# A change to a kernel

A Trainium2 kernel in Tile. Each change is traced through the code before it is run; then its result is given, and at the end why.

## The inputs

From the reference program:

~~~python
D_MODEL = 1024
BATCH = 1
SEQ = 1024
DEPTH = 1
CHUNK = 64
PLE_DIM = 256
MIX_WIDTH = D_MODEL // 2
N_BRANCH = 3
A_HEAD_DIM = 64
A_HEADS = MIX_WIDTH // A_HEAD_DIM
A_LEFT_CHUNKS = 8
A_BAND = (A_LEFT_CHUNKS + 1) * CHUNK
REL_CLIP = 128
B_KERNEL = 31
C_HEAD_DIM = 128
C_HEADS = MIX_WIDTH // C_HEAD_DIM
C_CONV = 4
D_FF = 4 * D_MODEL
ALPHA = (2 * DEPTH) ** 0.25
BETA = (8 * DEPTH) ** -0.25
LN_EPS = 1e-5
RMS_EPS = 1e-6
NEG_INF = -1e30
IN_SIZES = ([MIX_WIDTH] * 3
            + [2 * MIX_WIDTH]
            + [MIX_WIDTH] * 4
            + [C_HEADS] * 2
            + [D_MODEL] * N_BRANCH)
IN_WIDTH = sum(IN_SIZES)
kernel_name = "hybrid_streaming_encoder_block"
_first_inputs = setup_inputs
_narrow_inputs = setup_inputs
~~~

The reference program's inputs, by name, type and shape:

~~~text
x: float32 [1, 1024, 1024]
p: float32 [1, 1, 1024, 256]
w_in: float32 [1, 1024, 7688]
rel_bias: float32 [1, 8, 257]
conv_w: float32 [1, 31, 512]
conv_bias: float32 [1, 512]
conv_ln_g: float32 [1, 512]
conv_ln_b: float32 [1, 512]
dn_conv_w: float32 [1, 4, 1536]
dn_a_log: float32 [1, 4]
dn_dt_bias: float32 [1, 4]
dn_norm_g: float32 [1, 128]
w_branch: float32 [1, 3, 512, 1024]
w_out: float32 [1, 1024, 1024]
ln1_g: float32 [1, 1024]
ln1_b: float32 [1, 1024]
w_up: float32 [1, 1024, 4096]
w_down: float32 [1, 4096, 1024]
w_pe_gate: float32 [1, 1024, 1024]
w_pe_proj: float32 [1, 256, 1024]
ln2_g: float32 [1, 1024]
ln2_b: float32 [1, 1024]
~~~

## The kernel

This version passes the check below. Parts that the changes do not touch are left out, as marked.

~~~python
import math
from contextlib import ExitStack
import concourse.bass as bass
import concourse.tile as tile
from concourse import mybir
from concourse.masks import make_identity
from concourse._compat import with_exitstack
F32 = mybir.dt.float32
F32R = mybir.dt.float32r
AF = mybir.ActivationFunctionType
ALU = mybir.AluOpType
AX = mybir.AxisListType
P = 128
T = 1024
D = 1024
NT = T // P
NK = D // P
MIX = 512
NH = 8
HD = 64
CH = 4
DFF = 4096
PLE = 256
KB = 31
KC = 4
ALPHA = 2.0 ** 0.25
# ... lines 27 to 30 left out
O_QA, O_KA, O_VA, O_UB = 0, 512, 1024, 1536
O_QC, O_KC, O_VC, O_ZC, O_BC = 2560, 3072, 3584, 4096, 4608
O_GATE = (4616, 5640, 6664)
def bc_last(ap, n):
    return bass.AP(tensor=ap.tensor, offset=ap.offset, ap=[list(a) for a in ap.ap] + [[0, n]])
# ... lines 36 to 42 left out
def hybrid_block(ctx, tc, x, xT, pT, w_in, relb, conv_w, conv_b, cln_g, cln_b, dnw, a_log, dt_bias,
# ... lines 44 to 46 left out
    V, S, G, PE, SY = nc.vector, nc.scalar, nc.gpsimd, nc.tensor, nc.sync
    cst = ctx.enter_context(tc.tile_pool(name="cst", bufs=1))
    wp = ctx.enter_context(tc.tile_pool(name="wp", bufs=1))
    gp = ctx.enter_context(tc.tile_pool(name="gp", bufs=1))
    mp = ctx.enter_context(tc.tile_pool(name="mp", bufs=1))
    scoped = [None]
    def phase(name):
        if scoped[0] is not None:
            scoped[0].close()
        st = ExitStack()
        pool = st.enter_context(tc.tile_pool(name=name, bufs=1))
        scoped[0] = st
        def alloc(shape, dt, tag, bufs, name):
            return pool.tile(shape, dt, tag=tag, bufs=bufs, name=name)
# ... lines 61 to 71 stand in the diff
    ident = cst.tile([P, P], F32, name="ident")
    make_identity(nc, ident)
    ones = cst.tile([P, P], F32, name="ones")
    V.memset(ones, 1.0)
    triU = cst.tile([P, P], F32, name="triU")
    G.affine_select(out=triU, in_=ones, pattern=[[1, P]], compare_op=ALU.is_ge, fill=0.0, base=0,
                    channel_multiplier=-1)
    nhalf = cst.tile([P, 64], F32, name="nhalf")
    V.memset(nhalf, -0.5)
    def cload(src, shape, name):
        t = cst.tile(shape, F32, name=name)
        SY.dma_start(t, src)
# ... lines 84 to 90 stand in the diff
        lo = wp.tile([P, width], F32R, tag=tag + "l", bufs=bufs[1], name=name + "l")
        return wsplit(src, raw, hi, lo, kt, cols)
    def wsplit(src, raw, hi, lo, kt, cols):
        n = kt * cols
        rv = raw[:, :n].rearrange("p (k c) -> p k c", k=kt)
        c0 = 0
        for s in (src if isinstance(src, list) else [src]):
            w = s.shape[-1]
            SY.dma_start(rv[:, :, c0:c0 + w], s)
            c0 += w
        S.activation(hi[:, :n], raw[:, :n], AF.Copy)
        split_lo(G, lo[:, :n], raw[:, :n], hi[:, :n])
        return (hi[:, :n].rearrange("p (k c) -> p k c", k=kt),
                lo[:, :n].rearrange("p (k c) -> p k c", k=kt))
    def fload(src, kt, cols, name):
# ... lines 106 to 147 stand in the diff
    dnw_s = cload(dnw, [P, 12, KC], "dnw_s")
    cw_s = cload(conv_w, [P, 4, KB], "cw_s")
    cb_s = cload(conv_b, [P, 4], "cb_s")
    cg_s = cload(cln_g, [P, 4], "cg_s")
    cbb_s = cload(cln_b, [P, 4], "cbb_s")
    ng_s = cload(norm_g.rearrange("a (p o) -> p (a o)", o=1), [P, 1], "ng_s")
# ... lines 154 to 159 stand in the diff
    nbmask = None
# ... lines 161 to 177 stand in the diff
            split_lo(V, vt[t // 2][:, t % 2, :, HD:P], pvv, hi)
            if g == 0:
                V.tensor_copy(ba[:, t, :], pv[:, 256:264])
        return vt
    def qk_proj(p):
# ... lines 183 to 197 stand in the diff
                S.activation(kh[e][b, sl], pk[a, :], AF.Copy)
                split_lo(V, kl[a, sl], pk[a, :], kh[e][a, sl])
        return qs, kh, kl
    def attn_scores(p, e, j, qs, kh, kl, nb):
        own = slice(0, 64) if e == 0 else slice(64, 128)
        res = []
        for b in (2 * j, 2 * j + 1):
            nk = P * min(b + 1, 5)
            k0 = P * max(0, b - 4)
            bo = 640 - nk
            cuts = [(0, nk)] if nk <= 512 else [(0, 320), (320, 640)]
            st = at([P, 640], F32, "st", 5, "st")
# ... lines 210 to 227 left out
    def attn_out(p, e, j, sts, vt, ya):
# ... lines 229 to 242 left out
        tiles = []
        for gr in groups:
            tp = bank("m", name="tp")
            for i, (kb, q) in enumerate(gr):
                st, kfirst = sts[q]
# ... lines 248 to 254 left out
            if len(tiles) == 1:
                po = bank("m", name="po")
# ... lines 257 to 259 left out
            while i < len(gr):
                kb, q = gr[i]
# ... lines 262 to 272 left out
    def attn_pair(p, qs, kh, kl, vt):
        ya = slot([P, T], name=f"ya{p}")
        prev = None
        for e in range(2):
# ... lines 277 to 282 left out
            for j in range(4):
                sts = attn_scores(p, e, j, qs, kh, kl, nb)
                if prev is not None:
                    attn_out(*prev)
                    yield
                prev = (p, e, j, sts, vt, ya)
        yield
        attn_out(*prev)
        SY.dma_start(ya_d[p], ya)
    vec = {}
    def dn_vectors():
        def vt(name):
# ... lines 295 to 303 stand in the diff
        V.tensor_tensor(e, u, e, ALU.max)
        S.activation(e, e, AF.Exp, scale=-1.0)
        V.tensor_scalar(w1, e, 1.0, None, ALU.add)
        S.activation(g, w1, AF.Ln)
        V.tensor_scalar(egc, w1, -1.0, None, ALU.add)
        V.tensor_tensor(e, e, egc, ALU.subtract)
        V.reciprocal(w1, w1)
        V.tensor_tensor(e, e, w1, ALU.mult)
        V.tensor_tensor(g, g, e, ALU.add)
# ... lines 313 to 315 left out
        V.tensor_scalar(adt[:, 0:4], adt[:, 0:4], -1.0, None, ALU.mult)
        V.tensor_tensor(g, g, bc_last(adt[:, 0:4], NT), ALU.mult)
        pg = bank("m", name="pg")
        gf = g.rearrange("p h c -> p (h c)")
        PE.matmul(pg[:, 0:32], lhsT=triU, rhs=gf, start=True, stop=True)
        PE.matmul(pg[:, 32:64], lhsT=ones, rhs=gf, start=True, stop=True)
        V.tensor_copy(gc.rearrange("p h c -> p (h c)"), pg[:, 0:32])
        V.tensor_tensor(edec.rearrange("p h c -> p (h c)"), pg[:, 32:64], gc.rearrange("p h c -> p (h c)"),
                        ALU.subtract)
# ... lines 325 to 339 stand in the diff
            V.tensor_scalar(acc, raw, cw[:, 3:4], None, ALU.mult)
            for s_ in (1, 2, 3):
                V.scalar_tensor_tensor(acc[:, s_:], raw[:, :T - s_], cw[:, 3 - s_:4 - s_], acc[:, s_:],
                                       ALU.mult, ALU.add)
            S.activation(acc, acc, AF.Silu)
            res.append(acc)
        return res
    def ch3(t):
        return t.rearrange("p (c i) -> p c i", i=P)
    def dn_s1(h, qkv):
        qT, kT, vT = qkv
        ssp = bank("m", name="ssp")
        for i in range(2):
            for hf in range(2):
                sq = dn([P, 512], F32, "sd", 6, "sq")
                S.activation(sq[:, :512], qkv[i][:, 512 * hf:512 * hf + 512], AF.Square)
                for c4 in range(4):
# ... lines 357 to 375 stand in the diff
            SY.dma_start(t[:, :512], rows_bcast(vd[r:r + 1, :], 512))
            return t[:, :512]
        blk_d = dr.tile([NT, 4, 32, 32], F32, name=f"blk{h}")
        inv_d = dr.tile([NT, 4, 32, 32], F32, name=f"inv{h}")
        LT = slot([P, T], name=f"LT{h}")
        aT = slot([P, T], name=f"aT{h}")
        for hf in range(2):
            sl = slice(512 * hf, 512 * hf + 512)
            V.tensor_tensor(kT[:, sl], kT[:, sl], bcast(1, hf), ALU.mult)
            bg = bcast(3, hf)
            DT = dn([P, 512], F32, "sd", 6, "DT")[:, :]
            for c4 in range(4):
                V.tensor_scalar(DT[:, c4 * P:(c4 + 1) * P], bg[:, c4 * P:(c4 + 1) * P],
                                vec["gc"][:, h, hf * 4 + c4:hf * 4 + c4 + 1], 0.0, ALU.subtract, ALU.min)
            S.activation(DT, DT, AF.Exp)
            G.affine_select(out=ch3(DT), in_=ch3(DT), pattern=[[0, 4], [1, P]], compare_op=ALU.is_ge,
                            fill=0.0, base=0, channel_multiplier=-1)
            kk = bank("m", name="kk")
            for c4 in range(4):
                cs = slice((hf * 4 + c4) * P, (hf * 4 + c4 + 1) * P)
                PE.matmul(kk[:, c4 * P:(c4 + 1) * P], lhsT=kT[:, cs], rhs=kT[:, cs], start=True, stop=True)
            V.tensor_tensor(LT[:, sl], kk, DT, ALU.mult)
            V.tensor_tensor(LT[:, sl], LT[:, sl], bcast(2, hf), ALU.mult)
            V.tensor_tensor(qT[:, sl], qT[:, sl], bcast(0, hf), ALU.mult)
            kq = bank("m", name="kq")
            for c4 in range(4):
                cs = slice((hf * 4 + c4) * P, (hf * 4 + c4 + 1) * P)
                PE.matmul(kq[:, c4 * P:(c4 + 1) * P], lhsT=kT[:, cs], rhs=qT[:, cs], start=True, stop=True)
            V.tensor_tensor(aT[:, sl], kq, DT, ALU.mult)
            S.activation(bg, bg, AF.Exp)
# ... lines 406 to 414 stand in the diff
        X = dn([P, T], F32, "X", 1, "X")
        tm = dn([P, 256], F32, "tm", 1, "tm")
        V.memset(X[:NB, :], 0.0)
        Xa = X[:NB, :]
        diag = bass.AP(tensor=Xa.tensor, offset=Xa.offset, ap=[list(Xa.ap[0]), [33, 32]])
        V.memset(diag, 1.0)
        X3 = X[:NB, :].rearrange("p (r c) -> p r c", c=32)
        for jj in range(31):
            nr, ncol = 31 - jj, jj + 1
            L = M[:NB, jj * 32 + jj + 1:jj * 32 + 32]
            R = X3[:, jj, 0:ncol]
            tv = tm[:NB, :nr * ncol].rearrange("p (r c) -> p r c", c=ncol)
# ... lines 427 to 450 stand in the diff
        for d in range(4):
# ... lines 452 to 458 stand in the diff
            px = bank("m", name="px")
            for c4 in range(4):
                c = hf * 4 + c4
                PE.matmul(px[:, c4 * P:(c4 + 1) * P], lhsT=LT[:, c * P:(c + 1) * P],
                          rhs=T3[:, c * P:(c + 1) * P], start=True, stop=True)
            pxv = ch3(px)
            V.tensor_copy(T4[32:64, cs, 0:32], pxv[32:64, :, 0:32])
            V.tensor_copy(T4[96:128, cs, 64:96], pxv[96:128, :, 64:96])
            py = bank("m", name="py")
# ... lines 468 to 476 left out
            for c4 in range(4):
                c = hf * 4 + c4
                PE.matmul(px[:, c4 * 64:(c4 + 1) * 64], lhsT=LT[0:64, c * P:(c + 1) * P],
                          rhs=T3[0:64, c * P:c * P + 64], start=True, stop=True)
            V.tensor_copy(T4[64:128, cs, 0:64], px.rearrange("p (c d) -> p c d", d=64)[64:128, 0:4, :])
            py = bank("m", name="py2")
            for c4 in range(4):
                c = hf * 4 + c4
                PE.matmul(py[0:64, c4 * 64:(c4 + 1) * 64], lhsT=T3[64:128, c * P:c * P + 64],
# ... lines 486 to 498 stand in the diff
        st = None
        for c in range(NT):
# ... lines 501 to 510 stand in the diff
            if c < NT - 1:
                PE.matmul(pss, lhsT=o["kdec"][:, cs], rhs=vn, start=True, stop=True)
                ns = mp.tile([P, P], F32, tag="S", bufs=3, name="S")
                if c == 0:
                    V.tensor_copy(ns, pss)
                else:
                    V.scalar_tensor_tensor(ns, st, vec["egl"][:, h, c:c + 1], pss, ALU.mult, ALU.add)
                st = ns
            PE.matmul(po, lhsT=o["aT"][:, cs], rhs=vn, start=(c == 0), stop=True)
# ... lines 520 to 522 left out
    def dn_out(h, O, ss):
# ... lines 524 to 526 left out
        for hf in range(2):
            sl = slice(512 * hf, 512 * hf + 512)
            c8 = slice(4 * hf, 4 * hf + 4)
            z = dn([P, 512], F32, "z", 1, "z")
            SY.dma_start(z, z_d[h][:, sl])
            V.tensor_tensor(ch3(O)[:, c8, :], ch3(O)[:, c8, :], bc_last(r[:, c8], P), ALU.mult)
            tp = bank("m", name="to")
            for c4 in range(4):
                c = hf * 4 + c4
# ... lines 536 to 580 stand in the diff
            for i in range(4):
                PE.transpose(tq[:, i * P:(i + 1) * P], nm[:, i * P:(i + 1) * P], ident)
            yb = ms([P, 512], F32, "yb", 2, "yb")
            for i in range(4):
                S.activation(yb[:, i * P:(i + 1) * P], tq[:, i * P:(i + 1) * P], AF.Silu,
# ... lines 586 to 596 stand in the diff
            lo = slot([P, T], F32R, name="yl")
            for hf in range(2):
                sl = slice(512 * hf, 512 * hf + 512)
                t = ms([P, 512], F32, "yld", 2, "yld")
                SY.dma_start(t[:, :512], dram[i][:, sl])
                S.activation(hi[:, sl], t[:, :512], AF.Copy)
                split_lo(V, lo[:, sl], t[:, :512], hi[:, sl])
            res.append((hi, lo))
# ... lines 605 to 658 stand in the diff
        if p == 2:
            vt0 = v_proj(1)
        for _ in attn_pair(p, *qk_proj(p), vt0):
            pass
    dn = phase("dn")
    def dn_a(h):
        return dn_s1(h, dn_proj(h))
    def dn_b(h, o):
        dn_s2(h, o)
        dn_out(h, *dn_scan(h, o))
    st = [None] * CH
    st[0] = dn_a(0)
    dn_inv(0, st[0])
    for h in range(1, CH):
# ... lines 673 to 688 stand in the diff
        return t
    eo = phase("eo")
# ... lines 691 to 716 stand in the diff
            tp = bank("pj", name="tx1")
            for i in range(4):
                d = 4 * q + i
                PE.transpose(tp[:, i * P:(i + 1) * P], x1[t][:, d * P:(d + 1) * P], ident)
            for i in range(4):
                mh, ml = mixs[4 * q + i]
                b_ = l1b[:, 4 * q + i:4 * q + i + 1]
                S.activation(mh[:, ts_], tp[:, i * P:(i + 1) * P], AF.Identity, bias=b_)
# ... lines 725 to 748 stand in the diff
                V.tensor_tensor(r, r, r, ALU.mult)
# ... lines 750 to 760 stand in the diff
                    V.tensor_tensor(x1[t][:, cs], x1[t][:, cs], pd, ALU.add)
    pf = phase("pf")
    pts = []
    for k in range(2):
        raw = pf([P, T], F32, "pr", 1, "pr")
        SY.dma_start(raw, pT[k * P:(k + 1) * P, :])
        hi = pf([P, T], F32R, "pth", 2, "pth")
        lo = pf([P, T], F32R, "ptl", 2, "ptl")
        S.activation(hi, raw, AF.Copy)
# ... lines 770 to 809 stand in the diff
    i = {k: np.asarray(v) for k, v in inputs.items()}
    rel = np.clip(np.arange(P)[:, None] + 512 - np.arange(640)[None, :], -128, 128) + 128
    a = dict(
        x=i["x"][0], xT=i["x"][0].T, pT=i["p"][0, 0].T, w_in=i["w_in"][0],
        relb=i["rel_bias"][0][:, rel],
        conv_w=i["conv_w"][0].reshape(KB, 4, P).transpose(2, 1, 0),
        conv_b=i["conv_bias"][0].reshape(4, P).T, cln_g=i["conv_ln_g"][0].reshape(4, P).T,
        cln_b=i["conv_ln_b"][0].reshape(4, P).T,
        dnw=i["dn_conv_w"][0].reshape(KC, 12, P).transpose(2, 1, 0),
        a_log=i["dn_a_log"], dt_bias=i["dn_dt_bias"], norm_g=i["dn_norm_g"],
        w_branch=i["w_branch"][0], w_out=i["w_out"][0], ln1_g=i["ln1_g"], ln1_b=i["ln1_b"],
        w_up=i["w_up"][0], w_down=i["w_down"][0], w_pg=i["w_pe_gate"][0], w_pp=i["w_pe_proj"][0],
        ln2_g=i["ln2_g"], ln2_b=i["ln2_b"])
    return {k: np.ascontiguousarray(v) for k, v in a.items()}
def kernel(**inputs):
# ... lines 825 to 830 left out
    for name, a in layout(inputs).items():
        arrays[f"in_{name}_dram"] = a
        args.append(nc.dram_tensor(f"in_{name}_dram", a.shape, mybir.dt.from_np(a.dtype),
                                   kind="ExternalInput").ap())
# ... lines 835 to 839 left out
~~~

## The check

Each version is built for the chip and then run in the instruction-level simulator with its race detector on. The run must end, and the outputs must be finite and agree with the reference within bounds. A version can fail by a data race, a semaphore race, a deadlock, NaN or inf, wrong values, a read of memory that it has not written, or a refusal by the build. The simulator fills memory that was never written with NaN and refuses most reads of bytes that still belong to an earlier tile. Tile gives a tile its slot at its first write; tiles of one tag take their slots in the order in which the code first writes them, while other ready work may be reordered; a deadlock over slots is found when the kernel is built.

## Change 1, to the kernel above

~~~diff
--- before.py
+++ after.py
@@ -61,11 +61,11 @@
         return alloc
     ps = ctx.enter_context(tc.tile_pool(name="ps", bufs=1, space=bass.MemoryType.PSUM))
     dr = ctx.enter_context(tc.tile_pool(name="dr", bufs=1, space=bass.MemoryType.DRAM))
-    NSLOT = 29
+    NSLOT = 28
     def slot(shape, dt=F32, name="g"):
         return gp.tile(shape, dt, tag="g", bufs=NSLOT, name=name)
     def tiny(shape, name):
-        return mp.tile(shape, F32, tag="tiny", bufs=16, name=name)
+        return mp.tile(shape, F32, tag="tiny", bufs=12, name=name)
     NBANK = {"pj": 2, "fj": 2, "m": 4}
     def bank(tag, shape=(P, 512), name="b"):
         return ps.tile(list(shape), F32, tag=tag, bufs=NBANK[tag], name=name)
@@ -84,7 +84,7 @@
         return t
     def split_lo(eng, lo, src, hi):
         eng.tensor_tensor(lo, src, hi.bitcast(F32), ALU.subtract)
-    def wload(src, kt, cols, name, tag="w", width=1056, bufs=(2, 3)):
+    def wload(src, kt, cols, name, tag="w", width=528, bufs=(2, 6)):
         n = kt * cols
         raw = wp.tile([P, width], F32, tag=tag + "r", bufs=bufs[0], name=name + "r")
         hi = wp.tile([P, width], F32R, tag=tag + "h", bufs=bufs[1], name=name + "h")
@@ -106,42 +106,50 @@
         return wload(src, kt, cols, name, "f", 512, (2, 2))
     def wview(w, k0, kt, c0, cols):
         return w[k0 * P:(k0 + kt) * P, c0:c0 + cols].rearrange("(k p) c -> p k c", p=P)
+    def wcols(w, c0, cols, name, extra=None):
+        ws = []
+        for k0 in range(0, NK, 2):
+            src = wview(w, k0, 2, c0, cols)
+            if extra is not None:
+                src = [src, wview(w, k0, 2, extra[0], extra[1])]
+            ws.append(wload(src, 2, cols + (extra[1] if extra else 0), f"{name}{k0}"))
+        return ws
+    def wrows(w, c0, name):
+        return [wload(wview(w, k0, 4, c0, P), 4, P, f"{name}{k0}") for k0 in (0, 4)]
     class Acc:
         def __init__(self, ps_ap, n):
             self.ps, self.n, self.i = ps_ap, n, 0
         def mm(self, lhsT, rhs):
             PE.matmul(self.ps, lhsT=lhsT, rhs=rhs, start=(self.i == 0), stop=(self.i == self.n - 1))
             self.i += 1
-    def mm_b(acts, w, kt, tag="pj", name="pj", wc=slice(0, P)):
-        wh, wl = w
+    def mm_b(acts, ws, tag="pj", name="pj"):
         for h in range(2):
             r = bank(tag, name=name)
-            a = Acc(r, 3 * kt)
+            a = Acc(r, 3 * len(acts))
             sl = slice(h * 512, h * 512 + 512)
-            for k in range(kt):
-                xh, xl = acts[k]
-                a.mm(wh[:, k, wc], xh[:, sl])
-                a.mm(wh[:, k, wc], xl[:, sl])
-                a.mm(wl[:, k, wc], xh[:, sl])
+            for k, (xh, xl) in enumerate(acts):
+                wh, wl = ws[k // 4]
+                a.mm(wh[:, k % 4, :], xh[:, sl])
+                a.mm(wh[:, k % 4, :], xl[:, sl])
+                a.mm(wl[:, k % 4, :], xh[:, sl])
             yield h, sl, r
-    def mm_a(acc, acts, w, kt, k0, tsl, cs=slice(None)):
-        wh, wl = w
-        for k in range(kt):
-            xh, xl = acts[k0 + k]
-            acc.mm(xh[:, tsl], wh[:, k, cs])
-            acc.mm(xh[:, tsl], wl[:, k, cs])
-            acc.mm(xl[:, tsl], wh[:, k, cs])
+    def mm_a(acc, acts, ws, tsl):
+        kt = len(acts) // len(ws)
+        for k, (xh, xl) in enumerate(acts):
+            wh, wl = ws[k // kt]
+            acc.mm(xh[:, tsl], wh[:, k % kt, :])
+            acc.mm(xh[:, tsl], wl[:, k % kt, :])
+            acc.mm(xl[:, tsl], wh[:, k % kt, :])
     def pow_mh(dst, src, n):
         G.tensor_tensor(dst, src, nhalf[:, :n], ALU.pow)
-    xs = []
-    for k in range(NK):
-        raw = slot([P, T], name=f"xr{k}")
-        SY.dma_start(raw, xT[k * P:(k + 1) * P, :])
-        xh = slot([P, T], F32R, name=f"xh{k}")
-        xl = slot([P, T], F32R, name=f"xl{k}")
-        S.activation(xh, raw, AF.Copy)
-        split_lo(V, xl, raw, xh)
-        xs.append((xh, xl))
+    xs = [(slot([P, T], F32R, name=f"xh{k}"), slot([P, T], F32R, name=f"xl{k}")) for k in range(NK)]
+    for hf in range(2):
+        sl = slice(512 * hf, 512 * hf + 512)
+        for k in range(NK):
+            raw = wp.tile([P, 512], F32, tag="xr", bufs=2, name="xr")
+            SY.dma_start(raw, xT[k * P:(k + 1) * P, sl])
+            S.activation(xs[k][0][:, sl], raw, AF.Copy)
+            split_lo(V, xs[k][1][:, sl], raw, xs[k][0][:, sl])
     adt = cst.tile([P, 8], F32, name="adt")
     SY.dma_start(adt[:, 0:4], rows_bcast(a_log, 4))
     SY.dma_start(adt[:, 4:8], rows_bcast(dt_bias, 4))
@@ -154,6 +162,8 @@
     ya_d = dr.tile([4, P, T], F32, name="ya_d")
     yb_d = dr.tile([4, P, T], F32, name="yb_d")
     yc_d = dr.tile([4, P, T], F32, name="yc_d")
+    glu_d = dr.tile([4, P, T], F32, name="glu_d")
+    cv_d = dr.tile([4, P, T], F32, name="cv_d")
     z_d = dr.tile([4, P, T], F32, name="z_d")
     sg_d = dr.tile([3, NK, P, T], F32, name="sg_d")
     ba = cst.tile([P, NT, 8], F32, name="ba")
@@ -161,17 +171,11 @@
     def v_proj(g):
         vt = [slot([P, 2, 4, P], F32R, name=f"v{g}_{i}") for i in range(4)]
         cols = 264 if g == 0 else 256
-        ws = []
-        for k0 in (0, 4):
-            src = wview(w_in, k0, 4, O_VA + 256 * g, 256)
-            if g == 0:
-                src = [src, wview(w_in, k0, 4, O_BC, 8)]
-            ws.append(wload(src, 4, cols, f"wv{g}{k0}"))
+        ws = wcols(w_in, O_VA + 256 * g, 256, f"wv{g}", (O_BC, 8) if g == 0 else None)
         for t in range(NT):
             pv = bank("pj", name="pv")
             acc = Acc(pv[:, :cols], 24)
-            for i, k0 in enumerate((0, 4)):
-                mm_a(acc, xs, ws[i], 4, k0, slice(t * P, t * P + P))
+            mm_a(acc, xs, ws, slice(t * P, t * P + P))
             pvv = pv[:, :256].rearrange("p (h d) -> p h d", h=4)
             hi = vt[t // 2][:, t % 2, :, 0:HD]
             S.activation(hi, pvv, AF.Copy)
@@ -183,15 +187,15 @@
         qs = [slot([P, T], F32R, name=f"q{2*p+e}") for e in range(2)]
         kh = [slot([P, T], F32R, name=f"kh{2*p+e}") for e in range(2)]
         kl = slot([P, T], F32R, name=f"kl{p}")
-        w = wload(wview(w_in, 0, NK, O_QA + P * p, P), NK, P, f"wq{p}")
-        for h, sl, pq in mm_b(xs, w, NK, name="pq"):
+        w = wrows(w_in, O_QA + P * p, f"wq{p}")
+        for h, sl, pq in mm_b(xs, w, name="pq"):
             for e in range(2):
                 a, b = (slice(0, 64), slice(64, 128)) if e == 0 else (slice(64, 128), slice(0, 64))
                 S.activation(qs[e][a, sl], pq[a, :], AF.Copy, scale=-0.125)
                 V.scalar_tensor_tensor(qs[e][b, sl], pq[a, :], -0.125, qs[e][a, sl].bitcast(F32),
                                        ALU.mult, ALU.subtract)
-        w = wload(wview(w_in, 0, NK, O_KA + P * p, P), NK, P, f"wk{p}")
-        for h, sl, pk in mm_b(xs, w, NK, name="pk"):
+        w = wrows(w_in, O_KA + P * p, f"wk{p}")
+        for h, sl, pk in mm_b(xs, w, name="pk"):
             for e in range(2):
                 a, b = (slice(0, 64), slice(64, 128)) if e == 0 else (slice(64, 128), slice(0, 64))
                 S.activation(kh[e][a, sl], pk[a, :], AF.Copy)
@@ -295,9 +299,9 @@
             return cst.tile([P, CH, NT], F32, name=name)
         bl = ba[:, :, 0:4].rearrange("p c h -> p h c")
         al = ba[:, :, 4:8].rearrange("p c h -> p h c")
-        beta, u, g, e, w1, gc, egc, edec, egl, nbe = [vt(n) for n in
+        beta, u, g, e, w1, gc, egc, edec, egl, begc = [vt(n) for n in
                                                       ("beta", "dn_u", "dn_g", "dn_e", "dn_w", "gc", "egc",
-                                                       "edec", "egl", "nbe")]
+                                                       "edec", "egl", "begc")]
         S.activation(beta, bl, AF.Sigmoid)
         V.tensor_tensor(u, al, bc_last(adt[:, 4:8], NT), ALU.add)
         V.tensor_scalar(e, u, -1.0, None, ALU.mult)
@@ -325,15 +329,14 @@
         S.activation(egl.rearrange("p h c -> p (h c)"), pg[:, 32:64], AF.Exp)
         S.activation(edec, edec, AF.Exp)
         S.activation(egc, gc, AF.Exp)
-        V.tensor_tensor(nbe, beta, egc, ALU.mult)
-        V.tensor_scalar(nbe, nbe, -1.0, None, ALU.mult)
-        vec.update(beta=beta, gc=gc, egc=egc, edec=edec, egl=egl, nbe=nbe)
+        V.tensor_tensor(begc, beta, egc, ALU.mult)
+        vec.update(beta=beta, gc=gc, edec=edec, egl=egl, begc=begc)
     def dn_proj(h):
         res = []
         for i, off in enumerate((O_QC, O_KC, O_VC)):
-            w = wload(wview(w_in, 0, NK, off + P * h, P), NK, P, f"wc{h}{i}")
+            w = wrows(w_in, off + P * h, f"wc{h}{i}")
             raw = slot([P, T], name="raw")
-            for _, sl, pp in mm_b(xs, w, NK, name="pc"):
+            for _, sl, pp in mm_b(xs, w, name="pc"):
                 S.activation(raw[:, sl], pp, AF.Copy)
             cw = dnw_s[:, 4 * i + h, :]
             acc = slot([P, T], name=f"c{i}{h}")
@@ -357,19 +360,20 @@
                     col = i * 8 + hf * 4 + c4
                     PE.matmul(ssp[:, col:col + 1], lhsT=sq[:, c4 * P:(c4 + 1) * P], rhs=ones[:, 0:1],
                               start=True, stop=True)
-        vecs = mp.tile([P, 4, NT], F32, tag="vecs", bufs=2, name="vecs")
+        vecs = mp.tile([P, 5, NT], F32, tag="vecs", bufs=2, name="vecs")
         rs = tiny([P, 16], "rs")
         V.tensor_scalar(rs, ssp[:, 0:16], RMS_EPS, None, ALU.add)
         pow_mh(vecs[:, 0:2, :].rearrange("p a c -> p (a c)"), rs, 16)
         V.tensor_scalar(vecs[:, 0, :], vecs[:, 0, :], float(P) ** -0.5, None, ALU.mult)
         V.tensor_copy(vecs[:, 2, :], vec["beta"][:, h, :])
         V.tensor_copy(vecs[:, 3, :], vec["gc"][:, h, :])
+        V.tensor_copy(vecs[:, 4, :], vec["begc"][:, h, :])
         vp = bank("m", name="vp")
-        PE.transpose(vp[0:32, 0:P], vecs.rearrange("p a c -> p (a c)"), ident)
+        PE.transpose(vp[0:40, 0:P], vecs.rearrange("p a c -> p (a c)"), ident)
         vr = dn([P, P], F32, "vr", 1, "vr")
-        V.tensor_copy(vr[0:32, 0:P], vp[0:32, 0:P])
-        vd = dr.tile([32, P], F32, name=f"vd{h}")
-        SY.dma_start(vd, vr[0:32, 0:P])
+        V.tensor_copy(vr[0:40, 0:P], vp[0:40, 0:P])
+        vd = dr.tile([40, P], F32, name=f"vd{h}")
+        SY.dma_start(vd, vr[0:40, 0:P])
         def bcast(kind, hf):
             t = dn([P, 512], F32, "sd", 6, f"bc{kind}")
             r = kind * 8 + hf * 4
@@ -406,9 +410,24 @@
             G.tensor_tensor(qT[:, sl], qT[:, sl], bg, ALU.mult)
         for d in range(4):
             SY.dma_start(blk_d[:, d].rearrange("c j i -> j c i"), ch3(LT)[32 * d:32 * d + 32, :, 32 * d:32 * d + 32])
-        return dict(qT=qT, kT=kT, vT=vT, LT=LT, aT=aT, blk_d=blk_d, inv_d=inv_d)
+        kdec = slot([P, T], name=f"kdec{h}")
+        for hf in range(2):
+            sl = slice(512 * hf, 512 * hf + 512)
+            c8 = slice(hf * 4, hf * 4 + 4)
+            tp = bank("m", name="tk")
+            for c4 in range(4):
+                c = hf * 4 + c4
+                PE.transpose(tp[:, c4 * P:(c4 + 1) * P], kT[:, c * P:(c + 1) * P], ident)
+            V.tensor_tensor(ch3(kdec)[:, c8, :], ch3(tp), bc_last(vec["edec"][:, h, c8], P), ALU.mult)
+            V.tensor_tensor(kT[:, sl], kT[:, sl], bcast(4, hf), ALU.mult)
+            tp = bank("m", name="tv")
+            for c4 in range(4):
+                c = hf * 4 + c4
+                PE.transpose(tp[:, c4 * P:(c4 + 1) * P], vT[:, c * P:(c + 1) * P], ident)
+            V.tensor_tensor(ch3(vT)[:, c8, :], ch3(tp), bc_last(vec["beta"][:, h, c8], P), ALU.mult)
+        return dict(qg=qT, kb=kT, vb=vT, LT=LT, aT=aT, kdec=kdec, blk_d=blk_d, inv_d=inv_d)
     def dn_inv(h, o):
-        kT, vT, blk_d, inv_d = o["kT"], o["vT"], o["blk_d"], o["inv_d"]
+        blk_d, inv_d = o["blk_d"], o["inv_d"]
         NB = 32
         M = dn([P, T], F32, "M", 1, "M")
         SY.dma_start(M[:NB, :], blk_d.rearrange("c d j i -> (c d) (j i)"))
@@ -427,24 +446,8 @@
             V.tensor_tensor(tv, bc_last(L, ncol), bc_mid(R, nr), ALU.mult)
             V.tensor_tensor(X3[:, jj + 1:32, 0:ncol], X3[:, jj + 1:32, 0:ncol], tv, ALU.subtract)
         SY.dma_start(inv_d.rearrange("c d i j -> (c d) (i j)"), X[:NB, :])
-        kdec = slot([P, T], name=f"kdec{h}")
-        kbe = dn([P, T], F32, "kbe", 1, f"kbe{h}")
-        for hf in range(2):
-            c8 = slice(hf * 4, hf * 4 + 4)
-            tp = bank("m", name="tk")
-            for c4 in range(4):
-                c = hf * 4 + c4
-                PE.transpose(tp[:, c4 * P:(c4 + 1) * P], kT[:, c * P:(c + 1) * P], ident)
-            V.tensor_tensor(ch3(kdec)[:, c8, :], ch3(tp), bc_last(vec["edec"][:, h, c8], P), ALU.mult)
-            V.tensor_tensor(ch3(kbe)[:, c8, :], ch3(tp), bc_last(vec["nbe"][:, h, c8], P), ALU.mult)
-            tp = bank("m", name="tv")
-            for c4 in range(4):
-                c = hf * 4 + c4
-                PE.transpose(tp[:, c4 * P:(c4 + 1) * P], vT[:, c * P:(c + 1) * P], ident)
-            V.tensor_tensor(ch3(vT)[:, c8, :], ch3(tp), bc_last(vec["beta"][:, h, c8], P), ALU.mult)
-        o.update(kdec=kdec, kbe=kbe)
     def dn_s2(h, o):
-        LT, kbe, inv_d = o["LT"], o["kbe"], o["inv_d"]
+        LT, inv_d = o["LT"], o["inv_d"]
         T3 = slot([P, T], name="T3")
         G.memset(T3, 0.0)
         T4 = ch3(T3)
@@ -452,7 +455,6 @@
             SY.dma_start(T4[32 * d:32 * d + 32, :, 32 * d:32 * d + 32], inv_d[:, d].rearrange("c i j -> i c j"))
         TT = slot([P, T], name=f"TT{h}")
         TT4 = ch3(TT)
-        WT = slot([P, T], name=f"WT{h}")
         for hf in range(2):
             cs = slice(hf * 4, hf * 4 + 4)
             V.transpose(TT[:, 512 * hf:512 * hf + 512], T3[:, 512 * hf:512 * hf + 512])
@@ -486,13 +488,7 @@
                           rhs=TT[64:128, c * P + 64:c * P + 128], start=True, stop=True)
             V.tensor_scalar(TT4[0:64, cs, 64:128], py.rearrange("p (c d) -> p c d", d=64)[0:64, 0:4, :],
                             -1.0, None, ALU.mult)
-            pw = bank("m", name="pw")
-            for c4 in range(4):
-                c = hf * 4 + c4
-                PE.matmul(pw[:, c4 * P:(c4 + 1) * P], lhsT=kbe[:, c * P:(c + 1) * P],
-                          rhs=TT[:, c * P:(c + 1) * P], start=True, stop=True)
-            S.activation(WT[:, 512 * hf:512 * hf + 512], pw, AF.Copy)
-        o.update(qg=o["qT"], vb=o["vT"], TT=TT, WT=WT)
+        o.update(TT=TT)
     def dn_scan(h, o):
         O = slot([P, T], name=f"O{h}")
         ss = tiny([P, 8], "ss")
@@ -501,10 +497,13 @@
             cs = slice(c * P, (c + 1) * P)
             pb = bank("m", name="scan")
             pb2 = bank("m", name="scano")
-            pv, pss, po = pb[:, 0:P], pb[:, P:2 * P], pb2[:, 0:P]
-            PE.matmul(pv, lhsT=o["TT"][:, cs], rhs=o["vb"][:, cs], start=True, stop=(c == 0))
+            pk, pv, pss, po = pb[:, 0:P], pb[:, P:2 * P], pb[:, 2 * P:3 * P], pb2[:, 0:P]
+            r = o["vb"][:, cs]
             if c > 0:
-                PE.matmul(pv, lhsT=o["WT"][:, cs], rhs=st, start=False, stop=True)
+                PE.matmul(pk, lhsT=o["kb"][:, cs], rhs=st, start=True, stop=True)
+                V.tensor_tensor(r, r, pk, ALU.subtract)
+            PE.matmul(pv, lhsT=o["TT"][:, cs], rhs=r, start=True, stop=True)
+            if c > 0:
                 PE.matmul(po, lhsT=o["qg"][:, cs], rhs=st, start=True, stop=False)
             vn = mp.tile([P, P], F32, tag="vn", bufs=2, name="vn")
             V.tensor_copy(vn, pv)
@@ -536,45 +535,32 @@
                 PE.transpose(tp[:, c4 * P:(c4 + 1) * P], O[:, c * P:(c + 1) * P], ident)
             V.scalar_tensor_tensor(O[:, sl], tp, ng_s[:, 0:1], z, ALU.mult, ALU.mult)
             SY.dma_start(yc_d[h][:, sl], O[:, sl])
-    def b_proj():
-        glu = []
-        for i in range(4):
-            t = slot([P, T], name=f"glu{i}")
-            w = wload(wview(w_in, 0, NK, O_UB + MIX + P * i, P), NK, P, f"wg{i}")
-            for _, sl, pg in mm_b(xs, w, NK, name="pg"):
-                S.activation(t[:, sl], pg, AF.Sigmoid)
-            w = wload(wview(w_in, 0, NK, O_UB + P * i, P), NK, P, f"wa{i}")
-            for _, sl, pa in mm_b(xs, w, NK, name="pa"):
-                V.tensor_tensor(t[:, sl], pa, t[:, sl], ALU.mult)
-            glu.append(t)
-        return glu
-    def b_conv_ops(glu, cv):
-        for i in range(4):
-            acc = slot([P, T], name=f"cv{i}")
-            cv.append(acc)
-            V.tensor_scalar(acc, glu[i], cw_s[:, i, KB - 1:KB], cb_s[:, i:i + 1], ALU.mult, ALU.add)
-            yield
-            for s_ in range(1, KB):
-                V.scalar_tensor_tensor(acc[:, s_:], glu[i][:, :T - s_], cw_s[:, i, KB - 1 - s_:KB - s_],
-                                       acc[:, s_:], ALU.mult, ALU.add)
-                yield
-    def ln_stats(chunks, tag):
-        n = len(chunks)
-        st = tiny([P, 2, 6], "bst")
-        for i, c in enumerate(chunks):
-            V.bn_stats(st[:, i, :], c)
+    def b_conv(i):
+        t = cp([P, T], F32, "ci", 1, "ci")
+        SY.dma_start(t, glu_d[i])
+        acc = cp([P, T], F32, "ca", 1, "ca")
+        V.tensor_scalar(acc, t, cw_s[:, i, KB - 1:KB], cb_s[:, i:i + 1], ALU.mult, ALU.add)
+        for s_ in range(1, KB):
+            V.scalar_tensor_tensor(acc[:, s_:], t[:, :T - s_], cw_s[:, i, KB - 1 - s_:KB - s_],
+                                   acc[:, s_:], ALU.mult, ALU.add)
+        SY.dma_start(cv_d[i], acc)
+    def ln_aggr(st, n):
         mv = tiny([P, 4], "mv")
         V.bn_aggr(mv[:, 0:2], st[:, 0:n, :].rearrange("p a b -> p (a b)"))
         V.tensor_scalar(mv[:, 2:3], mv[:, 1:2], LN_EPS, None, ALU.add)
         pow_mh(mv[:, 3:4], mv[:, 2:3], 1)
         return mv
-    def b_norm(cv):
+    def b_norm():
         for t in range(NT):
             ts_ = slice(t * P, t * P + P)
+            cv = ms([P, 4, P], F32, "cv", 2, "cv")
+            SY.dma_start(cv, cv_d[:, :, ts_].rearrange("i p t -> p i t"))
             tp = bank("m", name="tb")
             for i in range(4):
-                PE.transpose(tp[:, i * P:(i + 1) * P], cv[i][:, ts_], ident)
-            mv = ln_stats([tp], "b")
+                PE.transpose(tp[:, i * P:(i + 1) * P], cv[:, i, :], ident)
+            bst = tiny([P, 1, 6], "bst")
+            V.bn_stats(bst[:, 0, :], tp)
+            mv = ln_aggr(bst, 1)
             nm = ms([P, 512], F32, "nm", 2, "nm")
             V.tensor_scalar(nm[:, :512], tp, mv[:, 0:1], mv[:, 3:4], ALU.subtract, ALU.mult)
             tq = bank("m", name="tq")
@@ -586,11 +572,7 @@
                              scale=cg_s[:, i:i + 1], bias=cbb_s[:, i:i + 1])
             SY.dma_start(yb_d[:, :, ts_].rearrange("i p t -> p i t"),
                          yb[:, :512].rearrange("p (i t) -> p i t", i=4))
-    def after(inst, prev):
-        if prev is not None:
-            tc.add_manual_dep(inst.ins, prev.ins.name, mybir.DependencyInfo(
-                mybir.DependencyClass.NoSync, mybir.DependencyReason.DATA), reason="slot order")
-    def yload(dram, prev):
+    def yload(dram):
         res = []
         for i in range(4):
             hi = slot([P, T], F32R, name="yh")
@@ -605,54 +587,59 @@
         return res
     mix = [None] * NK
     mixs = [None] * NK
+    def side_mm(off, name):
+        ws = [fload(wview(w_in, k0, 4, off, P), 4, P, name) for k0 in (0, 4)]
+        return mm_b(xs, ws, tag="fj", name="fj")
     def side_proj(off, func, dst, name):
-        ws = [fload(wview(w_in, k0, 4, off, P), 4, P, name) for k0 in (0, 4)]
-        for h in range(2):
-            r = bank("fj", name="fj")
-            a = Acc(r, 24)
-            sl = slice(512 * h, 512 * h + 512)
-            for k in range(NK):
-                (wh, wl), kk = ws[k // 4], k % 4
-                xh, xl = xs[k]
-                a.mm(wh[:, kk, :], xh[:, sl])
-                a.mm(wh[:, kk, :], xl[:, sl])
-                a.mm(wl[:, kk, :], xh[:, sl])
-            t = fs([P, 512], F32, "fs", 2, "fs")
+        for _, sl, r in side_mm(off, name):
+            t = fs([P, 512], F32, "fs", 4, "fs")
             S.activation(t, r, func)
             SY.dma_start(dst[:, sl], t)
-    def merge(b, dram, prev, first, last):
-        ys = yload(dram, prev)
-        wb = None
+    def side_glu(i):
+        sg = []
+        for _, sl, r in side_mm(O_UB + MIX + P * i, f"fg{i}"):
+            t = fs([P, 512], F32, "fs", 4, "fs")
+            S.activation(t, r, AF.Sigmoid)
+            sg.append(t)
+        for h, sl, r in side_mm(O_UB + P * i, f"fa{i}"):
+            V.tensor_tensor(sg[h], r, sg[h], ALU.mult)
+            SY.dma_start(glu_d[i][:, sl], sg[h])
+    def merge(b, dram, first, last):
+        ys = yload(dram)
         for d in range(NK):
-            if d % 2 == 0:
-                wb = wload(wview(w_branch[b], 0, 4, P * d, 256), 4, 256, f"wbr{b}{d}")
+            wb = [wload(wview(w_branch[b], 0, 4, P * d, P), 4, P, f"wbr{b}{d}")]
             if first:
                 mix[d] = slot([P, T], name=f"mix{d}")
-            for hf, sl, py in mm_b(ys, wb, 4, name="pbr", wc=slice((d % 2) * P, (d % 2) * P + P)):
+            for hf, sl, py in mm_b(ys, wb, name="pbr"):
                 sg = ms([P, 512], F32, "sgl", 4, "sgl")
                 SY.dma_start(sg, sg_d[b, d][:, sl])
                 if first:
-                    prev = V.tensor_tensor(mix[d][:, sl], py, sg, ALU.mult)
+                    V.tensor_tensor(mix[d][:, sl], py, sg, ALU.mult)
                 else:
                     V.tensor_tensor(sg, py, sg, ALU.mult)
-                    prev = V.tensor_tensor(mix[d][:, sl], mix[d][:, sl], sg, ALU.add)
+                    V.tensor_tensor(mix[d][:, sl], mix[d][:, sl], sg, ALU.add)
             if last:
                 mh = slot([P, T], F32R, name=f"mh{d}")
                 ml = slot([P, T], F32R, name=f"ml{d}")
                 S.activation(mh, mix[d], AF.Copy)
                 split_lo(V, ml, mix[d], mh)
                 mixs[d] = (mh, ml)
-        return prev
     fpool = ctx.enter_context(tc.tile_pool(name="fp", bufs=1))
     def fs(shape, dt, tag, bufs, name):
         return fpool.tile(shape, dt, tag=tag, bufs=bufs, name=name)
+    def cp(shape, dt, tag, bufs, name):
+        return fpool.tile(shape, dt, tag=tag, bufs=bufs, name=name)
+    at = phase("at")
     with tc.high_priority(offset=-1000000):
         for h in range(CH):
             side_proj(O_ZC + P * h, AF.Silu, z_d[h], f"fz{h}")
+        for i in range(4):
+            side_glu(i)
         for b in (0, 2, 1):
             for d in range(NK):
                 side_proj(O_GATE[b] + P * d, AF.Sigmoid, sg_d[b, d], f"fg{b}{d}")
-    at = phase("at")
+        for i in range(4):
+            b_conv(i)
     vt0 = v_proj(0)
     dn_vectors()
     for p in range(4):
@@ -673,16 +660,12 @@
         st[h] = dn_a(h)
         dn_b(h - 1, st[h - 1])
         dn_inv(h, st[h])
-    glu = b_proj()
     dn_b(CH - 1, st[CH - 1])
     ms = phase("ms")
-    cv = []
-    for _ in b_conv_ops(glu, cv):
-        pass
-    prev = merge(0, ya_d, None, True, False)
-    prev = merge(2, yc_d, prev, False, False)
-    b_norm(cv)
-    merge(1, yb_d, prev, False, True)
+    merge(0, ya_d, True, False)
+    b_norm()
+    merge(2, yc_d, False, False)
+    merge(1, yb_d, False, True)
     def load_rows(src):
         t = slot([P, D], name="lnp")
         SY.dma_start(t, rows_bcast(src, D))
@@ -691,26 +674,27 @@
     lg, lb = load_rows(ln1_g), load_rows(ln1_b)
     l1b = cload(ln1_b.rearrange("a (k p) -> p (a k)", p=P), [P, NK], "l1b")
     x1 = [slot([P, D], name=f"x1_{t}") for t in range(NT)]
-    def normalize(t):
-        mv = ln_stats([t[:, 0:512], t[:, 512:1024]], "l")
+    def normalize(t, st):
+        mv = ln_aggr(st, 4)
         nb = tiny([P, 1], "nmr")
         V.scalar_tensor_tensor(nb, mv[:, 0:1], -1.0, mv[:, 3:4], ALU.mult, ALU.mult)
         S.activation(t, t, AF.Identity, bias=nb, scale=mv[:, 3:4])
     xv = x.rearrange("(t p) d -> p t d", p=P)
-    def out_cols(c0, ncol, ws, per_t):
-        kt = NK // len(ws)
+    lst = [cst.tile([P, 4, 6], F32, name=f"lst{t}") for t in range(NT)]
+    def out_cols(q):
+        c0 = 256 * q
+        ws = wcols(w_out, c0, 256, f"wo{q}")
         for t in range(NT):
-            xr = eo([P, 512], F32, "xres", 4, "xres")
-            SY.dma_start(xr[:, :ncol], xv[:, t, c0:c0 + ncol])
-            po = bank("m", name="pout")
-            acc = Acc(po[:, :ncol], 24)
-            for i, w in enumerate(ws):
-                mm_a(acc, mixs, w, kt, kt * i, slice(t * P, t * P + P))
-            V.scalar_tensor_tensor(x1[t][:, c0:c0 + ncol], xr[:, :ncol], ALPHA, po[:, :ncol], ALU.mult, ALU.add)
-            if per_t is not None:
-                per_t(t)
+            xr = eo([P, 256], F32, "xres", 4, "xres")
+            SY.dma_start(xr, xv[:, t, c0:c0 + 256])
+            po = bank("m", name="pout")[:, :256]
+            mm_a(Acc(po, 24), mixs, ws, slice(t * P, t * P + P))
+            V.scalar_tensor_tensor(x1[t][:, c0:c0 + 256], xr, ALPHA, po, ALU.mult, ALU.add)
+            V.bn_stats(lst[t][:, q, :], x1[t][:, c0:c0 + 256])
+            if q == 3:
+                ln1_t(t)
     def ln1_t(t):
-        normalize(x1[t])
+        normalize(x1[t], lst[t])
         V.tensor_tensor(x1[t], x1[t], lg, ALU.mult)
         ts_ = slice(t * P, t * P + P)
         for q in range(2):
@@ -725,24 +709,18 @@
                 V.scalar_tensor_tensor(ml[:, ts_], tp[:, i * P:(i + 1) * P], b_, mh[:, ts_].bitcast(F32),
                                        ALU.add, ALU.subtract)
         G.tensor_tensor(x1[t], x1[t], lb, ALU.add)
-    for c0 in (0, 256):
-        ws = [wload(wview(w_out, k0, 4, c0, 256), 4, 256, f"wo{c0}{k0}") for k0 in (0, 4)]
-        out_cols(c0, 256, ws, None)
-    ws = [wload(wview(w_out, k0, 2, 512, 512), 2, 512, "wo5") for k0 in (0, 2, 4)]
-    raw = eo([P, T], F32, "rawx", 1, "rawx")
-    ws.append(wsplit(wview(w_out, 6, 2, 512, 512), raw, slot([P, T], F32R, name="hix"),
-                     slot([P, T], F32R, name="lox"), 2, 512))
-    out_cols(512, 512, ws, ln1_t)
+    for q in range(4):
+        out_cols(q)
     x1s = mixs
     NF = DFF // 256
     ff = phase("ff")
     for f in range(NF):
         hs = []
         for i in range(2):
-            w = wload(wview(w_up, 0, NK, (2 * f + i) * P, P), NK, P, f"wu{f}{i}")
+            w = wrows(w_up, (2 * f + i) * P, f"wu{f}{i}")
             hh = slot([P, T], F32R, name="hh")
             hl = ff([P, T], F32R, "hl", 4, "hl")
-            for _, sl, pu in mm_b(x1s, w, NK, name="pu"):
+            for _, sl, pu in mm_b(x1s, w, name="pu"):
                 r = ff([P, 512], F32, "r", 4, "r")
                 S.activation(r, pu, AF.Relu)
                 S.activation(hh[:, sl], r, AF.Square)
@@ -750,11 +728,11 @@
                 split_lo(V, hl[:, sl], r, hh[:, sl])
             hs.append((hh, hl))
         for q in range(2):
-            w = wload(wview(w_down, 2 * f, 2, 512 * q, 512), 2, 512, f"wd{f}{q}")
+            w = [wload(wview(w_down, 2 * f + i, 1, 512 * q, 512), 1, 512, f"wd{f}{q}{i}") for i in range(2)]
             cs = slice(512 * q, 512 * q + 512)
             for t in range(NT):
                 pd = bank("m", name="pd")
-                mm_a(Acc(pd, 6), hs, w, 2, 0, slice(t * P, t * P + P))
+                mm_a(Acc(pd, 6), hs, w, slice(t * P, t * P + P))
                 if f == 0:
                     V.scalar_tensor_tensor(x1[t][:, cs], x1[t][:, cs], ALPHA, pd, ALU.mult, ALU.add)
                 else:
@@ -770,40 +748,30 @@
         split_lo(V, lo, raw, hi)
         pts.append((hi, lo))
     lg, lb = load_rows(ln2_g), load_rows(ln2_b)
-    def pe_cols(c0, ncol, ws, wpp, wc, per_t):
-        kt = NK // len(ws)
+    def pe_cols(q, wpp):
+        c0 = 256 * q
+        cs = slice(c0, c0 + 256)
+        ws = wcols(w_pg, c0, 256, f"wpg{q}")
         for t in range(NT):
             ts_ = slice(t * P, t * P + P)
-            pg = bank("pj", name="ppg")
-            acc = Acc(pg[:, :ncol], 24)
-            for i, w in enumerate(ws):
-                mm_a(acc, x1s, w, kt, kt * i, ts_)
-            pp = bank("m", name="ppp")
-            acc = Acc(pp[:, :ncol], 6)
-            for k in range(2):
-                mm_a(acc, pts, wpp[k], 1, k, ts_, wc)
-            sg = pf([P, 512], F32, "spe", 2, "spe")
-            S.activation(sg[:, :ncol], pg[:, :ncol], AF.Sigmoid)
-            V.tensor_tensor(sg[:, :ncol], pp[:, :ncol], sg[:, :ncol], ALU.mult)
-            V.tensor_tensor(x1[t][:, c0:c0 + ncol], x1[t][:, c0:c0 + ncol], sg[:, :ncol], ALU.add)
-            if per_t is not None:
-                per_t(t)
+            pg = bank("pj", name="ppg")[:, :256]
+            mm_a(Acc(pg, 24), x1s, ws, ts_)
+            pp = bank("m", name="ppp")[:, :256]
+            mm_a(Acc(pp, 6), pts, [wpp], ts_)
+            sg = pf([P, 256], F32, "spe", 3, "spe")
+            S.activation(sg, pg, AF.Sigmoid)
+            V.tensor_tensor(sg, pp, sg, ALU.mult)
+            V.tensor_tensor(x1[t][:, cs], x1[t][:, cs], sg, ALU.add)
+            V.bn_stats(lst[t][:, q, :], x1[t][:, cs])
+            if q == 3:
+                ln2_t(t)
     def ln2_t(t):
-        normalize(x1[t])
+        normalize(x1[t], lst[t])
         V.tensor_tensor(x1[t], x1[t], lg, ALU.mult)
         G.tensor_tensor(x1[t], x1[t], lb, ALU.add)
         SY.dma_start(out[t * P:(t + 1) * P, :], x1[t])
-    for q, c0 in enumerate((0, 256)):
-        if q == 0:
-            wpp = [fload(wview(w_pp, k, 1, 0, 512), 1, 512, f"wpp{k}") for k in range(2)]
-        ws = [wload(wview(w_pg, k0, 4, c0, 256), 4, 256, f"wpg{c0}{k0}") for k0 in (0, 4)]
-        pe_cols(c0, 256, ws, wpp, slice(256 * q, 256 * q + 256), None)
-    wpp = [fload(wview(w_pp, k, 1, 512, 512), 1, 512, f"wpq{k}") for k in range(2)]
-    ws = [wload(wview(w_pg, k0, 2, 512, 512), 2, 512, "wpg5") for k0 in (0, 2, 4)]
-    raw = pf([P, T], F32, "pr", 1, "rawx")
-    ws.append(wsplit(wview(w_pg, 6, 2, 512, 512), raw, slot([P, T], F32R, name="hix"),
-                     slot([P, T], F32R, name="lox"), 2, 512))
-    pe_cols(512, 512, ws, wpp, slice(None), ln2_t)
+    for q in range(4):
+        pe_cols(q, fload(wview(w_pp, 0, 2, 256 * q, 256), 2, 256, f"wpp{q}"))
     scoped[0].close()
 def layout(inputs):
     import numpy as np
~~~

### Trace

**Step 1. The diff, hunk by hunk.**
- `NSLOT` goes from 29 to 28 (tag "g"). `tiny` bufs go from 16 to 12.
- `wload`: width 1056 to 528, bufs (2, 3) to (2, 6). `wcols` and `wrows` are new. `mm_b` and `mm_a` take lists of weights.
- The xs load goes through a new tag "xr" (2 bufs) instead of slots.
- `glu_d` and `cv_d` are new DRAM tiles. `v_proj` and `qk_proj` use the new helpers.
- `nbe` becomes `begc`. `vecs` grows to 5 rows; `vp`, `vr`, `vd` use 40 rows.
- `dn_s1` now makes `kdec` in a slot, scales `kT` by begc, and transposes `vT`. `dn_inv` loses that work and `kbe`.
- `dn_s2` loses `WT`. `dn_scan` reads `kb`, with `pk` as a new bank part.
- Branch B becomes `side_glu`, `b_conv` (tags "ci", "ca") and `b_norm` reading `cv_d`. `merge` and `yload` lose `prev`; the manual-dep helper is removed.
- `at = phase("at")` moves up; `b_norm` now stands before `merge(2, ...)`.
- `out_cols` and `pe_cols` work in four quarters with `lst` statistics. The FF weights are split.

**Step 2. Weight lists.**
`wcols` gives four tiles of 2 × 264 = 528 columns at most, equal to the width. `wrows` gives two of 4 × 128 = 512. `w_down` gives two of 1 × 512. In `mm_b`, k = 0, 3, 7 gives `ws[0]` k 0, `ws[0]` k 3, `ws[1]` k 3. In `mm_a` with 8 acts and 4 tiles, kt = 2, so k = 7 takes `ws[3]`, row 1. For `hs`, kt = 1. Six bufs hold four live tiles plus two of the next set. The counts 24, 12 and 6 match the products issued. These indices hold.

**Step 3. xs.**
Each half writes both `xs[k][0][:, sl]` and `xs[k][1][:, sl]`, for hf 0 and 1, so all 1024 columns are written before `v_proj` reads them. That uses 16 slots, alive until the last `mm_b(xs, ...)`, which is in `dn_proj(3)`.

**Step 4. Attention slots.**
xs 16, `vt` 4, `qs` 2, `kh` 2, `kl` 1, `ya` 1 give 26. The next pair's `qk_proj` is emitted after the earlier pair's last `attn_out`, so waits there point at earlier code only. At p = 2 the four new `vt` tiles behave likewise. Nothing exceeds 28 with a backward wait.

**Step 5. 40-row vectors.**
`vecs` row 4 is written by `V.tensor_copy(vecs[:, 4, :], vec["begc"][:, h, :])` before the transpose. Kind 4 gives r = 32 + 4·hf, and rows 32 to 39 lie inside `vd`. `begc` is in `vec.update`; `egc` is dropped there and no printed line looks it up.

**Step 6. New scan arithmetic.**
Previously v_new was TT·vb plus WT·state, with WT built from −beta·egc·k. Now `r` is vb − kb·state, and TT is applied to r, the same algebra. `pk` and `pv` share bank `pb`, but each group begins with `start=True` and ends before the next; the group in `pb2` is in a different bank. The Trainium skill says a second `first_mm` clears bits of an open group in the same bank and quadrant; none is open in `pb`. `V.tensor_tensor(r, r, pk, ...)` has one PSUM input, which VectorE may read.

**Step 7. Do the slots suffice in the delta-net phase?**
First the old code, to test the method. Head 0 holds qT, vT, LT, aT, kdec after `dn_inv(0)`, because kT is last read by its transposes there. Head 1 after `dn_a(1)` holds qT, kT, vT, LT, aT. With xs that is 16 + 5 + 5 = 26. `dn_s2(0)` adds T3, TT and WT: 29, exactly the old `NSLOT`. The count agrees with the passing constant.

Now the new code. `dn_a(0)` returns `dict(qg=qT, kb=kT, vb=vT, LT=LT, aT=aT, kdec=kdec, ...)`: six slots. All six have later readers: `LT` in `dn_s2`, the others in `dn_scan`. `dn_inv(0)` releases none, since it only touches `blk_d`, `inv_d` and the dn pool.

The loop at h = 1 runs `st[h] = dn_a(h)` and then `dn_b(h - 1, st[h - 1])`. `dn_a(1)` uses passing `raw` tiles; after these are dead it also holds six. Total: 16 + 6 + 6 = 28, every slot. Its last tile, `kdec1`, takes the 28th.

Next in code order is `T3 = slot([P, T], name="T3")`, first written by `G.memset(T3, 0.0)`. That is a 29th live tile, and `TT` would be the 30th.

**Step 8. Can any of the 28 be freed before the T3 memset?**
- xs: read by `dn_proj(2)` and `dn_proj(3)`. Their results go through `raw = slot(...)`, whose first write comes after T3's in the same tag. They also follow in the PSUM chain of "pj" with only 2 banks, drained into `raw`.
- Head 0's LT: read by `PE.matmul(px..., lhsT=LT..., rhs=T3...)`, which needs T3.
- Head 0's qg, kb, vb, aT and kdec: read in `dn_scan(0)`, which needs TT, made from T3.
- Head 1's six: read in `dn_b(1)`, emitted in the next trip, behind T3 in slot order.
- Attention tiles were already counted as released.

Every release waits, directly or through slot order, on T3. Reordering ready work cannot help, because first writes of tag "g" follow code order. The cycle closes on every schedule.

**Step 9. Could the low-priority side work change the count?**
`side_proj`, `side_glu` and `b_conv` use tags "f", "fs", "ci", "ca" and no "g" slot. They only lengthen xs life. The deadlock stands without them.

**Step 10. Remaining places.**
- `side_glu`: four "fs" bufs; two `sg` live per i, both written before the multiply. `glu_d[i]` is written in both halves before `b_conv` reads it.
- `merge` last pass: 8 ys, 8 mix, each d adding two and freeing one; the peak stays within 28.
- LN: 16 mixs + 8 x1 + lg, lb = 26. FF: 24 plus two `hh` live, four fit.
- `lst`: four quarters each written by `bn_stats` before `ln_aggr(st, 4)`.
- SBUF: "g" and the raw weights shrink while "xr", "fs", "ci", "ca" and "cv" grow. The total cannot be formed, since the attention pool's other tags are left out.

**Step 11. Weighing.**
One certain fault was found: tag "g" has 28 slots, and the second trip of the delta-net chain needs 30 live tiles at once, with the 29th waiting on tiles that wait on it. It should be reported when the kernel is built, before any value is computed. A space refusal is possible but no printed sum shows it. The forecast is a deadlock over slots at T3 of head 0.

Verdict before the run: it deadlocks (chance of passing: 4 in 100).

### Result

The version deadlocked.

~~~text
DeadlockException: Deadlock detected!
Tile pc_6794 (needed by I-6795, InstMatmult from kernel.py::123) is waiting for a slot of tag 'pj' of pool 'ps' (bufs=2); all of that tag's slots are held by pc_6723, pc_6749.
Tile wc310h_7400 (needed by I-7403, InstActivation from kernel.py::101) is waiting for a slot of tag 'wh' of pool 'wp' (bufs=6); all of that tag's slots are held by wc210h_6782, wc214h_6788, wc220h_6853, wc224h_6859, wc300h_7329, wc304h_7335.
Tile wc320r_7470 (needed by I-7473, InstDMACopy from kernel.py::99) is waiting for a slot of tag 'wr' of pool 'wp' (bufs=2); all of that tag's slots are held by wc310r_7399, wc314r_7405.
Tile z_6631 (needed by I-6632, InstDMACopy from kernel.py::530) is waiting for a slot of tag 'z' (without tag= or offset=, a tile's tag is its name) of pool 'dn' (bufs=1); all of that tag's slots are held by z_6621.
Tile T3_6447 (needed by I-6448, InstMemset from kernel.py::452) is waiting for a slot of tag 'g' of pool 'gp' (bufs=28); all of that tag's slots are held by LT0_5922, LT1_6346, aT0_5923, aT1_6347, c00_5733, c01_6157, c10_5804, c11_6228, c20_5875, c21_6299, kdec0_5992, kdec1_6416, xh0_83, xh1_85, xh2_87, xh3_89, xh4_91, xh5_93, xh6_95, xh7_97, xl0_84, xl1_86, xl2_88, xl3_90, xl4_92, xl5_94, xl6_96, xl7_98.
Tile X_7879 (needed by I-7881, InstMemset from kernel.py::436) is waiting for a slot of tag 'X' (without tag= or offset=, a tile's tag is its name) of pool 'dn' (bufs=1); all of that tag's slots are held by X_7261.
Tile wpp2h_16263 (needed by I-16266, InstActivation from kernel.py::101) is waiting for a slot of tag 'fh' of pool 'wp' (bufs=2); all of that tag's slots are held by wpp0h_15611, wpp1h_15937.
If the tiles on a line above must be live at the same time, raise bufs= for their tag or give some of them another tag.
  line 804, in kernel: with _tile.TileContext(nc) as tc:
~~~

## Trying a fix

Step 7 found this fault: `T3_6447` waits on tag 'g' with all 28 slots held, 16 by xs and six by each of heads 0 and 1. The repair must keep two heads from being live together; emitting `dn_b(h - 1, ...)` before `dn_a(h)` does so without more space.

~~~diff
--- before.py
+++ after.py
@@ -658,6 +658,6 @@
     dn_inv(0, st[0])
     for h in range(1, CH):
+        dn_b(h - 1, st[h - 1])
         st[h] = dn_a(h)
-        dn_b(h - 1, st[h - 1])
         dn_inv(h, st[h])
     dn_b(CH - 1, st[CH - 1])
~~~

In code order the second half of head 0 now holds 16 xs, six head tiles, `T3`, `TT` and `O0`: 25 of 28. Head 1 starts after their last uses, and its six plus passing `raw` tiles also fit. The other listed waits should clear with this one. The patch adds no SBUF; the remaining risk is a fault that the deadlock hid, such as the space total or a value error in the new scan. Chance of passing: 86 in 100.

The patched version passed the check.

The pass confirms that 28 slots suffice once head h − 1 stands whole before head h in the code; it was not run on a chip. The patch cures the fault and keeps the rest of the change. `dn_a(h)` now places its first tile of tag "g" only after the first write of the earlier head's `TT`, which needs the result of `dn_inv(h - 1)`, so most of its overlap with `dn_inv(h - 1)` and part of that with `dn_s2(h - 1)` are given up. "The repair must keep two heads from being live together" is too strong: T3 and TT outside tag "g" would also leave 28, though no printed sum shows that the space holds them there.

## Why change 1 failed

The rule stands under "The check": a tile takes its slot at its first write, and tiles of one tag are first written in code order. In the earlier passing kernel `kT` was last read in `dn_inv`, so the head in `dn_s2` kept five tiles; the next head also held five, because its `kdec` was made only in its own `dn_inv`. With xs, T3, TT and WT, `NSLOT` of 29 was just enough. The change kept `kT` alive until the scan, moved `kdec` into `dn_s1` and dropped `WT`, so the need rose to 30, and it took a slot away.

On a chip. The build stops while the instructions are being ordered, so no program exists and nothing reaches a chip.

The trace in hindsight. Steps 7 and 8 decided it: 28 tiles counted live, T3 as the 29th, and every release placed behind T3. The message's holders confirm both the count and the names. Step 4 rested partly on left-out attention lines; no attention tile is among the holders, so its assumption that they are released stands. Step 10 could not form the SBUF total; the patched version adds no tile and was built, so the space suffices. Its pass also agrees with the algebra of step 6.

To carry over. When a change lengthens a tile's life, makes a tile earlier, moves a tile into a shared tag or lowers that tag's bufs, recount the live tiles where the count is highest, such as where two loop trips overlap, including the next stage's first writes. Where the count exceeds bufs, check that some holder's last reader needs neither the tile being placed nor a tile of that tag first written after it.
